# A change to a kernel

A Trainium2 kernel in Tile for eight cores. Each change is traced through the code before it is run; then its result is given, and at the end why.

## The inputs

From the reference program:

~~~python
D_MODEL = 1024
BATCH = 1
SEQ = 1024
DEPTH = 1
HEAD_DIM = 128
N_Q_HEADS = D_MODEL // HEAD_DIM
N_KV_HEADS = 2
D_ATTN = N_Q_HEADS * HEAD_DIM
D_KV = N_KV_HEADS * HEAD_DIM
WINDOW = 128
BLOCK = 128
ROPE_THETA = 10000.0
D_RNN = (5 * D_MODEL) // 4
RNN_BLOCK_W = 128
N_RNN_BLOCKS = D_RNN // RNN_BLOCK_W
CONV_W = 4
CONV_LEFT = 2
LRU_C = 8.0
N_DIRS = 2
ALPHA = (2.0 * DEPTH) ** 0.25
BETA = (8.0 * DEPTH) ** -0.25
LN_EPS = 1e-5
kernel_name = "hybrid_swa_rglru_deepnorm_encoder"
_drawn_inputs = setup_float32
def setup_float32(seed: int = 0) -> dict:
    key = jax.random.key(0)
    ks = jax.random.split(key, 20)
    total = 2 * D_ATTN + 2 * D_KV + 2 * D_RNN + 2 * D_MODEL
    f32 = jnp.float32
    x = jax.random.normal(ks[0], (BATCH, SEQ, D_MODEL), f32)
    col_scale = jnp.concatenate([
        jnp.ones((D_ATTN + D_KV,), f32),
        jnp.full((D_KV,), BETA, f32),
        jnp.ones((D_ATTN + 2 * D_RNN + 2 * D_MODEL,), f32)])
    w_in = jax.random.normal(ks[1], (DEPTH, D_MODEL, total), f32) * (D_MODEL ** -0.5) * col_scale
    b_in = 0.01 * jax.random.normal(ks[2], (DEPTH, total), f32)
    attn_sink = 0.5 * jax.random.normal(ks[3], (DEPTH, N_Q_HEADS), f32)
    conv_w = 0.5 * jax.random.normal(ks[4], (DEPTH, CONV_W, D_RNN), f32)
    conv_b = 0.01 * jax.random.normal(ks[5], (DEPTH, D_RNN), f32)
    gshape = (DEPTH, N_DIRS, N_RNN_BLOCKS, RNN_BLOCK_W, RNN_BLOCK_W)
    lru_wa = jax.random.normal(ks[6], gshape, f32) * (RNN_BLOCK_W ** -0.5)
    lru_ba = 0.01 * jax.random.normal(ks[7], (DEPTH, N_DIRS, D_RNN), f32)
    lru_wx = jax.random.normal(ks[8], gshape, f32) * (RNN_BLOCK_W ** -0.5)
    lru_bx = 0.01 * jax.random.normal(ks[9], (DEPTH, N_DIRS, D_RNN), f32)
    a_c = jax.random.uniform(ks[10], (DEPTH, N_DIRS, D_RNN), f32, 0.9, 0.999)
    a0 = a_c ** (1.0 / LRU_C)
    lru_lambda = jnp.log(a0) - jnp.log1p(-a0)
    w_branch_attn = jax.random.normal(ks[11], (DEPTH, D_ATTN, D_MODEL), f32) * (D_ATTN ** -0.5) * BETA
    w_branch_rnn = jax.random.normal(ks[12], (DEPTH, D_RNN, D_MODEL), f32) * (D_RNN ** -0.5) * BETA
    w_out = jax.random.normal(ks[13], (DEPTH, D_MODEL, D_MODEL), f32) * (D_MODEL ** -0.5) * BETA
    b_out = 0.01 * jax.random.normal(ks[14], (DEPTH, D_MODEL), f32)
    ln_gain = 1.0 + 0.02 * jax.random.normal(ks[15], (DEPTH, D_MODEL), f32)
    ln_bias = 0.02 * jax.random.normal(ks[16], (DEPTH, D_MODEL), f32)
    return {"x": x, "w_in": w_in, "b_in": b_in, "attn_sink": attn_sink,
            "conv_w": conv_w, "conv_b": conv_b, "lru_wa": lru_wa, "lru_ba": lru_ba,
            "lru_wx": lru_wx, "lru_bx": lru_bx, "lru_lambda": lru_lambda,
            "w_branch_attn": w_branch_attn, "w_branch_rnn": w_branch_rnn,
            "w_out": w_out, "b_out": b_out, "ln_gain": ln_gain, "ln_bias": ln_bias}
def setup_float32(seed=0):
    import zlib
    import numpy as np
    out = dict(_drawn_inputs(seed))
    spreads = {}
    factors = {'b_in': 6.366,
     'attn_sink': 22.57,
     'conv_b': 5.991,
     'lru_ba': 200.0,
     'lru_bx': 64.0,
     'w_branch_attn': 8.0,
     'b_out': 6.85,
     'ln_gain': 23.453,
     'ln_bias': 23.418}
    for name, (base, spread) in spreads.items():
        noise = np.random.default_rng([zlib.crc32(name.encode()), seed]).standard_normal(out[name].shape)
        drawn = base * np.exp(spread * noise) if base else spread * noise
        out[name] = __import__('jax').numpy.asarray(drawn.astype(out[name].dtype))
    for name, factor in factors.items():
        out[name] = (out[name] * factor).astype(out[name].dtype)
    return out
def setup_inputs():
    return {k: jnp.asarray(v).astype(jnp.bfloat16) for k, v in setup_float32(0).items()}
~~~

## The kernel

This version passes the check below. Parts that the changes do not touch are left out, as marked.

~~~python
import numpy as np
import ml_dtypes
import concourse.bass as bass
import concourse.tile as tile
from concourse import mybir
from concourse.libnrt import PhysicalAddress
from concourse.replica_groups import get_dma_mask_from_physical, logical_to_physical_core_id
AF = mybir.ActivationFunctionType
ALU = mybir.AluOpType
BF = mybir.dt.bfloat16
F32 = mybir.dt.float32
ENG = mybir.EngineType
ALPHA = 2.0 ** 0.25
SCALE = 128.0 ** -0.5
EPS = 1e-5
NEG = -1.0e30
NSEL = 216
def input_shard_spec():
    return {
        "attn_sink": (None, "hbm"),
        "conv_w": (None, None, "hbm"),
        "conv_b": (None, "hbm"),
# ... lines 23 to 30 left out
def _tables():
    half = 64
    inv = 10000.0 ** (-np.arange(half, dtype=np.float64) * (2.0 / 128.0))
    rope = np.zeros((4, 128, 2, 512), np.float32)
    mask = np.zeros((4, 128, 2, 384), np.float32)
# ... lines 36 to 39 left out
    small = np.zeros((4, 128, 128), np.float32)
# ... lines 41 to 56 left out
        mA = np.zeros((10, 4), np.float32)
# ... lines 58 to 70 left out
    ident = np.eye(128, dtype=np.float32)
    swap = np.roll(ident, 64, axis=1)
    sel = np.zeros((2, 128, NSEL), np.float32)
    for h in range(2):
# ... lines 75 to 79 left out
        for c, r in enumerate(brow):
            if c == 0:
                sel[h, r, 80:208] = 1.0
            else:
                sel[h, r, 207 + c] = 1.0
    return rope, mask, small, np.stack([ident, swap]), sel
def kernel(tc: tile.TileContext, ins: dict, outs: list) -> None:
    nc = tc.nc
    bf = ml_dtypes.bfloat16
    rope_np, mask_np, small_np, mats_np, sel_np = _tables()
    mask_np = -mask_np
# ... lines 91 to 93 left out
    mats_d = nc.inline_tensor(mats_np.astype(bf), name="matstab")
# ... lines 95 to 103 left out
    PS = bass.MemoryType.PSUM
    with tc.tile_pool(name="sb", bufs=1) as sb, tc.tile_pool(name="ps", bufs=6, space=PS) as ps, tc.tile_pool(name="tp", bufs=2, space=PS) as tpp, tc.tile_pool(name="wt", bufs=6) as wt_:
        ea_cm = tc.tile_pool(name="ea", bufs=1)
        ea = ea_cm.__enter__()
        warm = sb.tile([128, 1], F32, name="warm")
        c16 = sb.tile([128, 2], F32, name="c16")
# ... lines 110 to 112 left out
        junk = sb.tile([128, 512], BF, name="junk")
        nc.vector.memset(junk[:], 0.0)
        mats = sb.tile([128, 2, 128], BF, name="mats")
        nc.scalar.dma_start(out=mats[:], in_=mats_d[:, :, :].rearrange("m p f -> p m f"))
        ident = mats[:, 0, :]
        swap = mats[:, 1, :]
        idf = sb.tile([128, 128], F32, name="idf")
        xin = wt_.tile([128, 4, 1024], BF, name="xin", tag="w")
# ... lines 121 to 123 left out
        hx = ea.tile([3, 1024], BF, name="hx")
# ... lines 125 to 129 left out
        prow = sb.tile([111, 128], BF, name="prow")
        sel = sb.tile([128, NSEL], BF, name="sel")
# ... lines 132 to 136 left out
        def wload(name, col0, width, off, pieces=1):
            t = wt_.tile([128, 8, width], BF, name=name, tag="w")
            st_ = 8 // pieces
            for i in range(pieces):
                nc.sync.dma_start(out=t[:, i * st_:(i + 1) * st_, :], in_=w3[:, i * st_:(i + 1) * st_, bass.ds(off + col0, width)])
            return t
        wxr = wt_.tile([128, 8, 640], BF, name="wxr", tag="w")
# ... lines 144 to 149 left out
        small = sb.tile([128, 128], F32, name="small")
        nc.sync.dma_start(out=small[:], in_=small_d[bass.ds(g, 1), :, :].rearrange("o p f -> p (o f)"))
        wlru = ea.tile([128, 2, 2, 5, 128], BF, name="wlru")
# ... lines 153 to 158 left out
        wkk = sb.tile([128, 8, 128], BF, name="wkk")
        nc.sync.dma_start(out=wkk[:], in_=w3[:, :, bass.ds(h * 128 + 1024, 128)])
        wq = wload("wq", 0, 512, h * 512)
        rope = ea.tile([128, 2, 512], BF, name="rope")
        nc.sync.dma_start(out=rope[:], in_=rope_d[bass.ds(g, 1)].rearrange("o p a f -> p (o a) f"))
        wv = sb.tile([128, 8, 128], BF, name="wv")
        nc.sync.dma_start(out=wv[:], in_=w3[:, :, bass.ds(h * 128 + 1280, 128)])
        wma = wload("wma", 5120, 512, h * 512)
        mask = sb.tile([128, 2, 384], BF, name="mask")
        nc.sync.dma_start(out=mask[:], in_=mask_d[bass.ds(g, 1)].rearrange("o p a f -> p (o a) f"))
        sink = sb.tile([128, 4], F32, name="sink")
        sinkb = sb.tile([128, 4], BF, name="sinkb")
# ... lines 171 to 174 left out
        wba = wt_.tile([128, 4, 1024], BF, name="wba", tag="w")
        wbr = wt_.tile([128, 5, 1024], BF, name="wbr", tag="w")
        nc.sync.dma_start(out=wbr[:], in_=ins["w_branch_rnn"][0].rearrange("(k p) c -> p k c", p=128))
        nc.sync.dma_start(out=wba[:], in_=ins["w_branch_attn"][0].rearrange("(k p) c -> p k c", p=128))
        def late_loads():
            xres = lp.tile([128, 1024], BF, name="xres")
            gb = lp.tile([128, 3, 1024], BF, name="gb")
            nc.sync.dma_start(out=xres[:], in_=xs[bass.ds(pid * 128, 128), :])
            for i, nm_ in ((2, "b_out"), (0, "ln_gain"), (1, "ln_bias")):
                nc.sync.dma_start(out=gb[:, i, :], in_=ins[nm_][:, :].to_broadcast([128, 1024]))
            wo = []
            for c in range(2):
                t = wt_.tile([128, 8, 512], BF, name="wo%d" % c, tag="w")
                nc.sync.dma_start(out=t[:], in_=ins["w_out"][0].rearrange("(k p) c -> p k c", p=128)[:, :, c * 512:(c + 1) * 512])
                wo.append(t)
            return xres, gb, wo
        rc = sb.tile([20, 4, 128], F32, name="rc")
        smg = sb.tile([128, 2, 2, 2, 512], BF, name="smg")
        mrx = sb.tile([128, 1024], BF, name="mrx")
        yb = [sb.tile([128, 8, w_], BF, name="yb%d" % i_) for i_, w_ in enumerate((512, 512))]
        nc.gpsimd.memset(rc[:], 0.0)
        ones = sb.tile([111, 128], BF, name="ones")
        nc.gpsimd.memset(ones[:], 1.0)
        brow = sb.tile([111, 2, 512], BF, name="brow")
        for i in range(2):
            nc.gpsimd.tensor_mul(brow[:, i, :].rearrange("p (c f) -> p c f", c=4), prow[:, :].rearrange("p (o f) -> p o f", o=1).to_broadcast([111, 4, 128]), sel[0:111, 208 + i * 4:212 + i * 4].rearrange("p (c o) -> p c o", o=1).to_broadcast([111, 4, 128]))
        def psum():
            return ps.tile([128, 512], F32, name="acc", tag="acc")
        with tc.collective(replica_groups=[list(range(8))], shared_outs=[rc[:], smg[:], mrx[:], yb[0][:], yb[1][:]], sems=9) as cc:
            s_c, s_m, s_x, *s_y = cc.sems
            def send(arm, to, dst, src, sem):
                base = arm.logical - arm.logical % 8
                phys = logical_to_physical_core_id(base + to, arm.node_id_4)
                pa = PhysicalAddress.from_phys(phys, node_id=arm.node_id_4)
                m = get_dma_mask_from_physical(arm.pa.phys, phys)
                cc.remote_dma(dst, src, remote_sem=sem, pid=pa.pnc, routing_id=pa.rid, dma_engine_mask=m)
                return bin(m).count("1")
            ms = tc.manual_schedule(engines={ENG.PE, ENG.Activation, ENG.DVE, ENG.Pool})
            ms.__enter__()
            def spin(n):
                wp = tpp.tile([128, 512], F32, name="wp", tag="pt")
                for i in range(n):
                    nc.tensor.matmul(wp[:], lhsT=junk[:, 0:128], rhs=junk[:], start=True, stop=True)
            spin(7)
            xT = sb.tile([128, 8, 512], BF, name="xT")
            def xtrans(b):
                pt = tpp.tile([128, 8, 128], BF, name="pt", tag="pt")
                for k in range(8):
                    nc.tensor.transpose(pt[:, k, :], xin[:, b, k * 128:(k + 1) * 128], ident)
                lo_, hi_ = {0: (0, 126), 1: (128, 256), 2: (256, 384), 3: (385, 512)}[b]
                nc.vector.tensor_copy(xT[:, :, lo_:hi_], pt[:, :, lo_ - b * 128:hi_ - b * 128])
# ... lines 226 to 228 left out
            ph = ps.tile([128, 8, 4], BF, name="ph", tag="acc")
# ... lines 230 to 234 left out
            def xr_mm(k, n):
                nc.tensor.matmul(acc[n][:, 0:259], lhsT=wxr[:, k, n * 128:(n + 1) * 128], rhs=xT[:, k, 126:385], start=(k == 0), stop=(k == 7))
# ... lines 237 to 239 left out
            pp = tpp.tile([128, 80], F32, name="pp", tag="pt")
            nc.tensor.matmul(pp[:], lhsT=prow[:, :], rhs=sel[0:111, 0:80], start=True, stop=True)
            par = sb.tile([128, 80], F32, name="par")
            nc.vector.tensor_copy(par[:], pp[:])
            lam = par[:, 64:74]
            n4 = sb.tile([128, 10], F32, name="n4")
            lt = sb.tile([128, 10], F32, name="lt")
            lr = sb.tile([128, 10], F32, name="lr")
# ... lines 248 to 251 left out
            diag = ea.tile([128, 20, 128], BF, name="diag", tag="dq")
            for n in range(5):
                for jj in range(4):
                    c = jj * 5 + n
                    if n < 3:
                        nc.vector.tensor_scalar(diag[:, c, :], ident, par[:, 24 + c:25 + c], None, op0=ALU.mult)
                    else:
                        nc.scalar.activation(diag[:, c, :], ident, AF.Copy, scale=par[:, 24 + c:25 + c])
            phalf = sb.tile([128, 80], F32, name="phalf")
            bqs = sb.tile([128, 4], F32, name="bqs")
            nc.gpsimd.tensor_scalar(phalf[:], par[:], 0.5, None, op0=ALU.mult)
            nc.gpsimd.tensor_scalar(bqs[:], par[:, 0:4], -SCALE, None, op0=ALU.mult)
            nc.gpsimd.tensor_scalar(lr[:], lam, -1.0, 0.0, op0=ALU.mult, op1=ALU.max)
# ... lines 265 to 270 left out
            xr = ea.tile([128, 5, 260], BF, name="xr")
            for n in range(5):
# ... lines 273 to 275 left out
                nc.gpsimd.tensor_scalar(xr[:, n, 0:2], xr[:, n, 0:2], small[:, 0:1], None, op0=ALU.mult)
                nc.gpsimd.tensor_scalar(xr[:, n, 258:259], xr[:, n, 258:259], small[:, 1:2], None, op0=ALU.mult)
            xc = ea.tile([128, 5, 256], BF, name="xc")
            for n in range(5):
                pc = psum()
                for jj in range(4):
                    nc.tensor.matmul(pc[:, 0:256], lhsT=diag[:, jj * 5 + n, :], rhs=xr[:, n, jj:jj + 256], start=(jj == 0), stop=(jj == 3))
                nc.scalar.activation(xc[:, n, :], pc[:, 0:256], AF.Identity, bias=par[:, 19 + n:20 + n])
            a = sb.tile([128, 10, 256], F32, name="a")
            hs = sb.tile([128, 10, 256], BF, name="hs")
            tsum = sb.tile([128, 10], F32, name="tsum")
            wu = sb.tile([128, 10, 256], BF, name="wu")
            a2 = ea.tile([128, 10, 256], F32, name="a2")
            sq_ = ea.tile([128, 20, 128], BF, name="sq", tag="dq")
            sq = sq_[:].rearrange("p (n a) f -> p n (a f)", a=2)
            cs = sb.tile([128, 20], F32, name="cs")
            zero = sb.tile([128, 1], BF, name="zero")
            nc.gpsimd.memset(zero[:], 0.0)
            gts = {}
            def gate(d, n):
                u = d * 5 + n
                pg = psum()
                nc.tensor.matmul(pg[:, 0:256], lhsT=wlru[:, 0, d, n, :], rhs=xc[:, n, :], start=True, stop=True)
                nc.tensor.matmul(pg[:, 256:512], lhsT=wlru[:, 1, d, n, :], rhs=xc[:, n, :], start=True, stop=True)
                tr = ea.tile([128, 256], F32, name="tr", tag="tr", bufs=3)
                nc.scalar.activation(tr[:], pg[:, 0:256], AF.Tanh, scale=0.5, bias=phalf[:, 44 + u:45 + u], accum_out=tsum[:, u:u + 1])
                ti = ea.tile([128, 256], F32, name="ti", tag="ti", bufs=3)
                nc.scalar.activation(ti[:], pg[:, 256:512], AF.Tanh, scale=0.5, bias=phalf[:, 54 + u:55 + u])
                nc.gpsimd.tensor_scalar(a[:, u, :], tr[:], 1.0, n4[:, u:u + 1], op0=ALU.add, op1=ALU.mult)
                gts[u] = ti
            def gate_u(d, n):
                u = d * 5 + n
                nc.vector.scalar_tensor_tensor(wu[:, u, :], gts[u][:], 1.0, xc[:, n, :], op0=ALU.add, op1=ALU.mult)
            def scan(u, init):
                sl = slice(None) if u < 5 else slice(None, None, -1)
                nc.vector.tensor_tensor_scan(hs[:, u, sl], a[:, u, sl], wu[:, u, sl], init, op0=ALU.mult, op1=ALU.add)
            kT = sb.tile([128, 512], BF, name="kT")
            qT = sb.tile([128, 4, 256], BF, name="qT")
            kb_ = ea.tile([128, 512], BF, name="kb")
            qb_ = ea.tile([128, 4, 256], BF, name="qb")
            v = sb.tile([128, 4, 128], BF, name="v")
            hold = {}
            def k_proj():
                pk = psum()
                for k in range(8):
                    nc.tensor.matmul(pk[:], lhsT=wkk[:, k, :], rhs=xT[:, k, :], start=(k == 0), stop=(k == 7))
                hold["k"] = pk
            def k_evac():
                nc.vector.tensor_scalar(kb_[:], hold["k"][:], par[:, 4:5], None, op0=ALU.add)
            def k_swap():
                pk2 = psum()
                nc.tensor.matmul(pk2[:], lhsT=swap, rhs=kb_[:], start=True, stop=True)
                hold["k2"] = pk2
            def k_rope():
                pk2 = hold["k2"]
                t1 = ea.tile([128, 512], BF, name="rt1", tag="rt1", bufs=2)
                t2 = ea.tile([128, 512], BF, name="rt2", tag="rt2", bufs=2)
                nc.vector.tensor_mul(t1[:], kb_[:], rope[:, 0, :])
                nc.vector.tensor_mul(t2[:], pk2[:], rope[:, 1, :])
                nc.vector.tensor_add(kT[:], t1[:], t2[:])
            def v_proj():
                pv = psum()
                for b in range(4):
                    for k in range(8):
                        nc.tensor.matmul(pv[:, b * 128:(b + 1) * 128], lhsT=xT[:, k, b * 128:(b + 1) * 128], rhs=wv[:, k, :], start=(k == 0), stop=False)
                    nc.tensor.matmul(pv[:, b * 128:(b + 1) * 128], lhsT=sel[0:111, 80:208], rhs=prow[:, :], start=False, stop=True)
                hold["v"] = pv
            def v_evac():
                nc.scalar.copy(v[:].rearrange("p b f -> p (b f)"), hold["v"][:])
            def q_proj(hp):
                pq = psum()
                for i in range(2):
                    hd = hp * 2 + i
                    for k in range(8):
                        nc.tensor.matmul(pq[:, i * 256:(i + 1) * 256], lhsT=wq[:, k, hd * 128:(hd + 1) * 128], rhs=xT[:, k, 128:384], start=(k == 0), stop=(k == 7))
                hold["q%d" % hp] = pq
            def q_evac(hp):
                pq = hold["q%d" % hp]
                for i in range(2):
                    hd = hp * 2 + i
                    nc.vector.tensor_scalar(qb_[:, hd, :], pq[:, i * 256:(i + 1) * 256], -SCALE, bqs[:, hd:hd + 1], op0=ALU.mult, op1=ALU.add)
            def q_swap(hp):
                pq2 = psum()
                nc.tensor.matmul(pq2[:], lhsT=swap, rhs=qb_[:, hp * 2:hp * 2 + 2, :], start=True, stop=True)
                hold["p%d" % hp] = pq2
            def q_rope(hp):
                pq2 = hold["p%d" % hp]
                t1 = ea.tile([128, 512], BF, name="rt1", tag="rt1", bufs=2)
                t2 = ea.tile([128, 512], BF, name="rt2", tag="rt2", bufs=2)
                cosb = rope[:, 0:1, 128:384].to_broadcast([128, 2, 256])
                sinb = rope[:, 1:2, 128:384].to_broadcast([128, 2, 256])
                (nc.gpsimd if hp else nc.vector).tensor_mul(t1[:].rearrange("p (a f) -> p a f", a=2), qb_[:, hp * 2:hp * 2 + 2, :], cosb)
                nc.vector.tensor_mul(t2[:].rearrange("p (a f) -> p a f", a=2), pq2[:].rearrange("p (a f) -> p a f", a=2), sinb)
                nc.vector.tensor_add(qT[:, hp * 2:hp * 2 + 2, :].rearrange("p a f -> p (a f)"), t1[:], t2[:])
            d0 = slice(0, 5)
            d1 = slice(5, 10)
            for n in range(5):
                gate(0, n)
            xtrans(0)
            xtrans(3)
            k_proj()
            for n in range(4):
                gate_u(0, n)
            gate(1, 0)
            gate(1, 1)
            k_evac()
            gate_u(0, 4)
# ... lines 383 to 410 left out
            q_rope(1)
            nc.scalar.activation(sq[:, d1, :], a2[:, d1, :], AF.Sqrt, bias=c16[:, 0:1])
            v_evac()
            def scans_a():
                nc.vector.tensor_mul(wu[:, d0, :], sq[:, d0, :], wu[:, d0, :])
                nc.gpsimd.tensor_mul(wu[:, d1, :], sq[:, d1, :], wu[:, d1, :])
                for u in range(10):
                    scan(u, 0.0)
                nc.vector.tensor_copy(cs[:, 10:15], hs[:, 0:5, 255])
                nc.vector.tensor_copy(cs[:, 15:20], hs[:, 5:10, 0])
            csT = sb.tile([20, 128], F32, name="csT")
            def carry_send():
                pcs = tpp.tile([20, 128], F32, name="pcs", tag="pt")
                nc.tensor.transpose(pcs[:], cs[:], idf[:])
                nc.vector.tensor_copy(csT[:], pcs[:])
            def carry_post():
                for arm in tc.SwitchCoreId([ENG.Pool], n=128):
                    r = arm.logical % 8
                    for t in range(4):
                        to = 2 * t + r % 2
                        if to != r:
                            send(arm, to, rc[:, r // 2, :], csT[:], s_c)
            sgr = sb.tile([128, 5, 256], BF, name="sgr")
            sga = sb.tile([128, 4, 256], BF, name="sga")
            def silu_mm(*units):
                pg = psum()
                for half, (wt, n, bcol, dst) in enumerate(units):
                    for k in range(8):
                        nc.tensor.matmul(pg[:, half * 256:half * 256 + 256], lhsT=wt[:, k, n * 128:(n + 1) * 128], rhs=xT[:, k, 128:384], start=(k == 0), stop=(k == 7))
                for half, (wt, n, bcol, dst) in enumerate(units):
                    nc.scalar.activation(dst[:, n, :], pg[:, half * 256:half * 256 + 256], AF.Silu, bias=par[:, bcol:bcol + 1])
            ur = [(wgr, n, 14 + n, sgr) for n in range(5)]
            ua = [(wga, n, 5 + n, sga) for n in range(4)]
            smine = sb.tile([128, 2, 2, 512], BF, name="smine")
            def sig(b, i):
                wt = (wma, wmr)[i]
                pm = psum()
                for k in range(8):
                    nc.tensor.matmul(pm[:], lhsT=xT[:, k, (1 + b) * 128:(2 + b) * 128], rhs=wt[:, k, :], start=(k == 0), stop=False)
                nc.tensor.matmul(pm[:], lhsT=ones[:], rhs=brow[:, i, :], start=False, stop=True)
                tm = sb.tile([128, 512], BF, name="tm", tag="tm", bufs=2)
                nc.scalar.activation(tm[:], pm[:], AF.Tanh, scale=0.5)
                nc.gpsimd.tensor_scalar(smine[:, b, i, :], tm[:], 0.5, 0.5, op0=ALU.mult, op1=ALU.add)
            ag = sb.tile([128, 4, 256], BF, name="ag")
            atn = {}
            def scores_init(b):
                nm = sb.tile([128, 4], F32, name="nm", tag="nm", bufs=2)
                rs = sb.tile([128, 4], F32, name="rs", tag="rs", bufs=2)
                es = sb.tile([128, 4], F32, name="es", tag="es", bufs=2)
                p = sb.tile([128, 4, 384], BF, name="p", tag="p", bufs=2)
                atn[b] = (p, rs, es, nm)
            def scores_mm(b):
                hold["s%d" % b] = []
                for hd in range(4):
                    s_ = psum()
                    nc.tensor.matmul(s_[:, 0:384], lhsT=qT[:, hd, b * 128:(b + 1) * 128], rhs=kT[:, b * 128:b * 128 + 384], start=True, stop=True)
                    hold["s%d" % b].append(s_)
            def softmax(b):
                p, rs, es, nm = atn[b]
                for hd in range(4):
                    s_ = hold["s%d" % b][hd]
                    sm = sb.tile([128, 384], F32, name="sm", tag="sm", bufs=3)
                    nc.vector.tensor_tensor_reduce(out=sm[:], in0=s_[:, 0:384], in1=mask[:, b, :], scale=1.0, scalar=sink[:, hd:hd + 1], op0=ALU.add, op1=ALU.min, accum_out=nm[:, hd:hd + 1])
                    nc.scalar.activation(p[:, hd, :], sm[:], AF.Exp, scale=-1.0, bias=nm[:, hd:hd + 1], accum_out=rs[:, hd:hd + 1])
                nc.vector.tensor_sub(es[:], nm[:], sink[:])
                nc.scalar.activation(es[:], es[:], AF.Exp)
            def norm(b):
                p, rs, es, nm = atn[b]
                nc.vector.tensor_add(rs[:], rs[:], es[:])
                nc.vector.reciprocal(rs[:], rs[:])
                dg = lp.tile([128, 4, 128], BF, name="dg", tag="dg", bufs=2)
                for hd in range(4):
                    nc.vector.tensor_scalar(dg[:, hd, :], ident, rs[:, hd:hd + 1], None, op0=ALU.mult)
                atn[b] = (p, dg)
            def attend(b):
                p, dg = atn[b]
                po = psum()
                pTs = []
                for kb in range(3):
                    pt = tpp.tile([128, 4, 128], F32, name="ptp", tag="pt")
                    for hd in range(4):
                        nc.tensor.matmul(pt[:, hd, :], lhsT=p[:, hd, kb * 128:(kb + 1) * 128], rhs=dg[:, hd, :], start=True, stop=True)
                    pT = lp.tile([128, 512], BF, name="pT", tag="pT", bufs=3)
                    nc.scalar.copy(pT[:], pt[:].rearrange("p a f -> p (a f)"))
                    pTs.append(pT)
                hold["po%d" % b] = (po, pTs)
            def attend2(b):
                po, pTs = hold["po%d" % b]
                for kb in range(3):
                    nc.tensor.matmul(po[:], lhsT=v[:, b + kb, :], rhs=pTs[kb][:], start=(kb == 0), stop=(kb == 2))
            def attend3(b):
                po, pTs = hold["po%d" % b]
                nc.vector.tensor_mul(ag[:, :, b * 128:(b + 1) * 128], po[:].rearrange("p (a f) -> p a f", a=4), sga[:, :, b * 128:(b + 1) * 128])
            def carry_wait():
                for arm in tc.SwitchCoreId([ENG.Pool], n=128):
                    r = arm.logical % 8
                    tot = 0
                    for t in range(4):
                        to = 2 * t + r % 2
                        if to != r:
                            phys = logical_to_physical_core_id(arm.logical - r + to, arm.node_id_4)
                            tot += bin(get_dma_mask_from_physical(phys, arm.pa.phys)).count("1")
                    cc.wait_inc(s_c, tot, acquire=[rc[:]])
            def carries():
                af = lp.tile([128, 10, 4], F32, name="af")
                ef = lp.tile([128, 10, 4], F32, name="ef")
                prc = tpp.tile([128, 4, 20], F32, name="prc", tag="pt")
                for t in range(4):
                    nc.tensor.transpose(prc[:, t, :], rc[:, t, :], idf[0:20, 0:20])
                nc.vector.tensor_mul(af[:], prc[:, :, 0:10].rearrange("p s k -> p k s"), small[:, 8:48].rearrange("p (k s) -> p k s", s=4))
                nc.vector.tensor_add(af[:], af[:], small[:, 48:88].rearrange("p (k s) -> p k s", s=4))
                nc.vector.tensor_mul(ef[:], prc[:, :, 10:20].rearrange("p s k -> p k s"), small[:, 88:128].rearrange("p (k s) -> p k s", s=4))
                caf = ca[:].rearrange("p k s -> p (k s)")
                aff = af[:].rearrange("p k s -> p (k s)")
                eff = ef[:].rearrange("p k s -> p (k s)")
                nc.vector.tensor_tensor_scan(caf[:, 0:20], aff[:, 0:20], eff[:, 0:20], 0.0, op0=ALU.mult, op1=ALU.add)
                nc.vector.tensor_tensor_scan(caf[:, 20:40][:, ::-1], aff[:, 20:40][:, ::-1], eff[:, 20:40][:, ::-1], 0.0, op0=ALU.mult, op1=ALU.add)
            def correct(n):
                scan(n, ca[:, n, 3:4])
                scan(5 + n, ca[:, 5 + n, 0:1])
                hb = lp.tile([128, 256], BF, name="hb", tag="hb", bufs=2)
                nc.vector.tensor_add(hb[:], hs[:, n, :], hs[:, 5 + n, :])
                nc.vector.tensor_mul(rT[:, n, :], hb[:], sgr[:, n, :])
            def smg_send(b):
                for arm in tc.SwitchCoreId([ENG.Pool], n=128):
                    r = arm.logical % 8
                    for to in (r, r ^ 1):
                        lb = 0 if b != to % 2 else 1
                        send(arm, to, smg[:, r % 2, lb].rearrange("p b c -> p (b c)"), smine[:, b].rearrange("p b c -> p (b c)"), s_m)
            def smg_wait():
                for arm in tc.SwitchCoreId([ENG.Pool], n=128):
                    r = arm.logical % 8
                    tot = 0
                    for to in (r, r ^ 1):
                        phys = logical_to_physical_core_id(arm.logical - r + to, arm.node_id_4)
                        tot += 2 * bin(get_dma_mask_from_physical(phys, arm.pa.phys)).count("1")
                    cc.wait_inc(s_m, tot, acquire=[smg[:]])
            nc.gpsimd.tensor_scalar(sink[:], sinkb[:], -1.0, None, op0=ALU.mult)
            sig(0, 0)
            scores_init(0)
            scores_mm(0)
            softmax(0)
            scans_a()
            sig(0, 1)
            sig(1, 0)
            scores_init(1)
            scores_mm(1)
            sig(1, 1)
            silu_mm(ur[0], ur[1])
            carry_send()
            carry_post()
            smg_send(0)
            smg_send(1)
            ea_cm.__exit__(None, None, None)
            lp_cm = tc.tile_pool(name="lp", bufs=1)
            lp = lp_cm.__enter__()
            ca = lp.tile([128, 10, 4], F32, name="ca")
            rT = lp.tile([128, 5, 256], BF, name="rT")
            xres, gb, wo = late_loads()
            norm(0)
            softmax(1)
            attend(0)
            silu_mm(ur[2], ur[3])
            norm(1)
            silu_mm(ur[4], ua[0])
            attend2(0)
            carry_wait()
            carries()
            attend(1)
            silu_mm(ua[1], ua[2])
            silu_mm(ua[3])
            attend2(1)
            for n in range(5):
                correct(n)
            attend3(0)
            attend3(1)
            smg_wait()
            xb = lp.tile([128, 1024], F32, name="xb")
            nc.gpsimd.tensor_scalar(xb[:], xres[:], ALPHA, None, op0=ALU.mult)
            nc.gpsimd.tensor_add(xb[:], xb[:], gb[:, 2, :])
            nc.scalar.activation(warm[:], c16[:, 0:1], AF.Sqrt)
            mp = lp.tile([128, 2, 1024], BF, name="mp")
            mAs = {}
            def off(lb):
                return first if lb == 0 else (first * (-1) + 128)
            def branch_r(lb, c):
                pR = psum()
                for k in range(5):
                    nc.tensor.matmul(pR[:], lhsT=rT[:, k, bass.ds(off(lb), 128)], rhs=wbr[:, k, c * 512:(c + 1) * 512], start=(k == 0), stop=(k == 4))
                mA = lp.tile([128, 512], BF, name="mA", tag="mA", bufs=4)
                nc.vector.tensor_mul(mA[:], pR[:], smg[:, c, lb, 1, :])
                mAs[lb, c] = mA
            def branch_a_mm(lb, c):
                pA = psum()
                for k in range(4):
                    nc.tensor.matmul(pA[:], lhsT=ag[:, k, bass.ds(off(lb), 128)], rhs=wba[:, k, c * 512:(c + 1) * 512], start=(k == 0), stop=(k == 3))
                return pA
            def branch_a(lb, c):
                pA = branch_a_mm(lb, c)
                mR = lp.tile([128, 512], BF, name="mR", tag="mR", bufs=2)
                nc.vector.tensor_mul(mR[:], pA[:], smg[:, c, lb, 0, :])
                nc.vector.tensor_add(mp[:, lb, c * 512:(c + 1) * 512], mAs[lb, c][:], mR[:])
            branch_r(0, 0)
            branch_r(0, 1)
            branch_a(0, 0)
            branch_a(0, 1)
            for arm in tc.SwitchCoreId([ENG.Pool], n=128):
                r = arm.logical % 8
                tot = send(arm, r ^ 1, mrx[:], mp[:, 0, :], s_x)
                cc.wait_inc(s_x, tot, acquire=[mrx[:]])
            branch_r(1, 0)
            branch_r(1, 1)
            pA = [branch_a_mm(1, c) for c in range(2)]
            for c in range(2):
                nc.vector.tensor_add(mAs[1, c][:], mAs[1, c][:], mrx[:, c * 512:(c + 1) * 512])
            spin(4)
            mT = lp.tile([128, 8, 128], BF, name="mT")
            pt = tpp.tile([128, 8, 128], BF, name="pt", tag="pt")
            for c in range(2):
                mR = lp.tile([128, 512], BF, name="mR", tag="mR", bufs=2)
                nc.vector.tensor_mul(mR[:], pA[c][:], smg[:, c, 1, 0, :])
                nc.vector.tensor_add(mp[:, 1, c * 512:(c + 1) * 512], mAs[1, c][:], mR[:])
                for k in range(4 * c, 4 * c + 4):
                    nc.tensor.transpose(pt[:, k, :], mp[:, 1, k * 128:(k + 1) * 128], ident)
            spin(4)
            nc.scalar.copy(mT[:, 0:4, :], pt[:, 0:4, :])
            nc.scalar.copy(mT[:, 4:8, :], pt[:, 4:8, :])
            z = lp.tile([128, 1024], F32, name="z")
            bn = lp.tile([128, 4, 6], F32, name="bn")
            for c in range(4):
                pz = psum()
                for k in range(8):
                    nc.tensor.matmul(pz[:, 0:256], lhsT=mT[:, k, :], rhs=wo[c // 2][:, k, (c % 2) * 256:(c % 2) * 256 + 256], start=(k == 0), stop=(k == 7))
                nc.vector.tensor_add(z[:, c * 256:(c + 1) * 256], xb[:, c * 256:(c + 1) * 256], pz[:, 0:256])
                nc.vector.bn_stats(bn[:, c, :], z[:, c * 256:(c + 1) * 256])
            mv = lp.tile([128, 2], F32, name="mv")
            nc.vector.bn_aggr(mv[:], bn[:])
            rstd = lp.tile([128, 2], F32, name="rstd")
            nc.scalar.activation(rstd[:, 0:1], mv[:, 1:2], AF.Sqrt, bias=c16[:, 1:2])
            nc.vector.reciprocal(rstd[:, 1:2], rstd[:, 0:1])
            nmr = lp.tile([128, 1], F32, name="nmr")
            nc.vector.tensor_scalar(nmr[:], mv[:, 0:1], rstd[:, 1:2], -1.0, op0=ALU.mult, op1=ALU.mult)
            cut = [slice(0, 512), slice(512, 1024)]
            zn = [lp.tile([128, 512], BF, name="zn%d" % c) for c in range(2)]
            y = [lp.tile([128, 512], BF, name="y%d" % c) for c in range(2)]
            nc.scalar.activation(zn[1][:], z[:, cut[1]], AF.Identity, scale=rstd[:, 1:2], bias=nmr[:])
            nc.vector.tensor_scalar(zn[0][:], z[:, cut[0]], mv[:, 0:1], rstd[:, 1:2], op0=ALU.subtract, op1=ALU.mult)
            for c in range(2):
                nc.vector.tensor_mul(zn[c][:], zn[c][:], gb[:, 0, cut[c]])
                nc.vector.tensor_add(y[c][:], zn[c][:], gb[:, 1, cut[c]])
            tier = (0, 0, 1, 1, 2, 2, 2, 2).__getitem__
# ... lines 662 to 681 left out
~~~

## The check

Each version is built for the chip and then run in the instruction-level simulator with its race detector on. The run must end, and the outputs must be finite and agree with the reference within bounds. A version can fail by a data race, a semaphore race, a deadlock, NaN or inf, wrong values, a read of memory that it has not written, or a refusal by the build. The simulator fills memory that was never written with NaN and refuses most reads of bytes that still belong to an earlier tile. Tile gives a tile its slot at its first write; tiles of one tag take their slots in the order in which the code first writes them, while other ready work may be reordered; a deadlock over slots is found when the kernel is built. The race detector takes semaphore waits and drains, with what follows from them, as order. Queue order serves between TensorE's matmuls and transposes, except in the row-tile case below; on another engine it does not order a compute instruction's write after an earlier compute instruction's read, whatever the distance. It also counts as data races, when nothing orders them, two engines on one PSUM bank and 32-partition quadrant, reads included; two matmuls from different row tiles of one tiling mode into one bank and quadrant; and two Pool instructions in which different Q7 cores both read or both write the same 16 partitions, the cores being counted from each operand's start partition. A wait on an engine's compute instruction covers its earlier compute instructions. Most reads of SBUF or PSUM bytes last written under another tensor's name are refused, padding included.

## Change 1, to the kernel above

~~~diff
--- before.py
+++ after.py
@@ -82,7 +82,9 @@
                 sel[h, r, 80:208] = 1.0
             else:
                 sel[h, r, 207 + c] = 1.0
-    return rope, mask, small, np.stack([ident, swap]), sel
+    ah = np.float32(ml_dtypes.bfloat16(ALPHA))
+    al = np.float32(ALPHA - float(ah))
+    return rope, mask, small, np.stack([ident, swap, ident * ah, ident * al]), sel
 def kernel(tc: tile.TileContext, ins: dict, outs: list) -> None:
     nc = tc.nc
     bf = ml_dtypes.bfloat16
@@ -112,8 +114,8 @@
         nc.scalar.activation(warm[:], c16[:, 0:1], AF.Exp)
         junk = sb.tile([128, 512], BF, name="junk")
         nc.vector.memset(junk[:], 0.0)
-        mats = sb.tile([128, 2, 128], BF, name="mats")
-        nc.scalar.dma_start(out=mats[:], in_=mats_d[:, :, :].rearrange("m p f -> p m f"))
+        mats = sb.tile([128, 4, 128], BF, name="mats")
+        nc.scalar.dma_start(out=mats[:, 0:2, :], in_=mats_d[0:2, :, :].rearrange("m p f -> p m f"))
         ident = mats[:, 0, :]
         swap = mats[:, 1, :]
         idf = sb.tile([128, 128], F32, name="idf")
@@ -178,16 +180,20 @@
         nc.sync.dma_start(out=wba[:], in_=ins["w_branch_attn"][0].rearrange("(k p) c -> p k c", p=128))
         def late_loads():
             xres = lp.tile([128, 1024], BF, name="xres")
-            gb = lp.tile([128, 3, 1024], BF, name="gb")
+            gb = lp.tile([128, 2, 1024], BF, name="gb")
+            bo = lp.tile([1, 1024], BF, name="bo")
+            nc.vector.memset(xres[:, 0:1], 0.0)
             nc.sync.dma_start(out=xres[:], in_=xs[bass.ds(pid * 128, 128), :])
-            for i, nm_ in ((2, "b_out"), (0, "ln_gain"), (1, "ln_bias")):
-                nc.sync.dma_start(out=gb[:, i, :], in_=ins[nm_][:, :].to_broadcast([128, 1024]))
+            nc.sync.dma_start(out=mats[:, 2:4, :], in_=mats_d[2:4, :, :].rearrange("m p f -> p m f"))
+            nc.sync.dma_start(out=bo[:], in_=ins["b_out"][:, :])
             wo = []
             for c in range(2):
                 t = wt_.tile([128, 8, 512], BF, name="wo%d" % c, tag="w")
                 nc.sync.dma_start(out=t[:], in_=ins["w_out"][0].rearrange("(k p) c -> p k c", p=128)[:, :, c * 512:(c + 1) * 512])
                 wo.append(t)
-            return xres, gb, wo
+            for i, nm_ in enumerate(("ln_gain", "ln_bias")):
+                nc.sync.dma_start(out=gb[:, i, :], in_=ins[nm_][:, :].to_broadcast([128, 1024]))
+            return xres, gb, bo, wo
         rc = sb.tile([20, 4, 128], F32, name="rc")
         smg = sb.tile([128, 2, 2, 2, 512], BF, name="smg")
         mrx = sb.tile([128, 1024], BF, name="mrx")
@@ -253,10 +259,7 @@
             for n in range(5):
                 for jj in range(4):
                     c = jj * 5 + n
-                    if n < 3:
-                        nc.vector.tensor_scalar(diag[:, c, :], ident, par[:, 24 + c:25 + c], None, op0=ALU.mult)
-                    else:
-                        nc.scalar.activation(diag[:, c, :], ident, AF.Copy, scale=par[:, 24 + c:25 + c])
+                    nc.vector.tensor_scalar(diag[:, c, :], ident, par[:, 24 + c:25 + c], None, op0=ALU.mult)
             phalf = sb.tile([128, 80], F32, name="phalf")
             bqs = sb.tile([128, 4], F32, name="bqs")
             nc.gpsimd.tensor_scalar(phalf[:], par[:], 0.5, None, op0=ALU.mult)
@@ -276,7 +279,7 @@
                 nc.gpsimd.tensor_scalar(xr[:, n, 0:2], xr[:, n, 0:2], small[:, 0:1], None, op0=ALU.mult)
                 nc.gpsimd.tensor_scalar(xr[:, n, 258:259], xr[:, n, 258:259], small[:, 1:2], None, op0=ALU.mult)
             xc = ea.tile([128, 5, 256], BF, name="xc")
-            for n in range(5):
+            def conv(n):
                 pc = psum()
                 for jj in range(4):
                     nc.tensor.matmul(pc[:, 0:256], lhsT=diag[:, jj * 5 + n, :], rhs=xr[:, n, jj:jj + 256], start=(jj == 0), stop=(jj == 3))
@@ -369,14 +372,21 @@
                 nc.vector.tensor_add(qT[:, hp * 2:hp * 2 + 2, :].rearrange("p a f -> p (a f)"), t1[:], t2[:])
             d0 = slice(0, 5)
             d1 = slice(5, 10)
-            for n in range(5):
-                gate(0, n)
+            conv(0)
+            conv(1)
+            for n in range(2, 5):
+                gate(0, n - 2)
+                conv(n)
+            gate_u(0, 0)
+            gate(0, 3)
+            gate_u(0, 1)
+            gate(0, 4)
+            gate_u(0, 2)
             xtrans(0)
             xtrans(3)
+            gate(1, 0)
+            gate_u(0, 3)
             k_proj()
-            for n in range(4):
-                gate_u(0, n)
-            gate(1, 0)
             gate(1, 1)
             k_evac()
             gate_u(0, 4)
@@ -411,9 +421,10 @@
             q_rope(1)
             nc.scalar.activation(sq[:, d1, :], a2[:, d1, :], AF.Sqrt, bias=c16[:, 0:1])
             v_evac()
-            def scans_a():
+            def wu_mul():
                 nc.vector.tensor_mul(wu[:, d0, :], sq[:, d0, :], wu[:, d0, :])
                 nc.gpsimd.tensor_mul(wu[:, d1, :], sq[:, d1, :], wu[:, d1, :])
+            def scans_a():
                 for u in range(10):
                     scan(u, 0.0)
                 nc.vector.tensor_copy(cs[:, 10:15], hs[:, 0:5, 255])
@@ -469,7 +480,7 @@
                 p, rs, es, nm = atn[b]
                 for hd in range(4):
                     s_ = hold["s%d" % b][hd]
-                    sm = sb.tile([128, 384], F32, name="sm", tag="sm", bufs=3)
+                    sm = sb.tile([128, 384], F32, name="sm", tag="sm", bufs=4)
                     nc.vector.tensor_tensor_reduce(out=sm[:], in0=s_[:, 0:384], in1=mask[:, b, :], scale=1.0, scalar=sink[:, hd:hd + 1], op0=ALU.add, op1=ALU.min, accum_out=nm[:, hd:hd + 1])
                     nc.scalar.activation(p[:, hd, :], sm[:], AF.Exp, scale=-1.0, bias=nm[:, hd:hd + 1], accum_out=rs[:, hd:hd + 1])
                 nc.vector.tensor_sub(es[:], nm[:], sink[:])
@@ -525,12 +536,14 @@
                 eff = ef[:].rearrange("p k s -> p (k s)")
                 nc.vector.tensor_tensor_scan(caf[:, 0:20], aff[:, 0:20], eff[:, 0:20], 0.0, op0=ALU.mult, op1=ALU.add)
                 nc.vector.tensor_tensor_scan(caf[:, 20:40][:, ::-1], aff[:, 20:40][:, ::-1], eff[:, 20:40][:, ::-1], 0.0, op0=ALU.mult, op1=ALU.add)
-            def correct(n):
+            hbs = {}
+            def rescan(n):
                 scan(n, ca[:, n, 3:4])
                 scan(5 + n, ca[:, 5 + n, 0:1])
-                hb = lp.tile([128, 256], BF, name="hb", tag="hb", bufs=2)
-                nc.vector.tensor_add(hb[:], hs[:, n, :], hs[:, 5 + n, :])
-                nc.vector.tensor_mul(rT[:, n, :], hb[:], sgr[:, n, :])
+                hbs[n] = lp.tile([128, 256], BF, name="hb", tag="hb", bufs=3)
+                nc.gpsimd.tensor_add(hbs[n][:], hs[:, n, :], hs[:, 5 + n, :])
+            def rnn_out(n):
+                nc.vector.tensor_mul(rT[:, n, :], hbs[n][:], sgr[:, n, :])
             def smg_send(b):
                 for arm in tc.SwitchCoreId([ENG.Pool], n=128):
                     r = arm.logical % 8
@@ -550,99 +563,114 @@
             scores_init(0)
             scores_mm(0)
             softmax(0)
-            scans_a()
+            wu_mul()
             sig(0, 1)
-            sig(1, 0)
             scores_init(1)
             scores_mm(1)
+            softmax(1)
+            scans_a()
+            sig(1, 0)
+            smg_send(0)
             sig(1, 1)
+            smg_send(1)
             silu_mm(ur[0], ur[1])
             carry_send()
             carry_post()
-            smg_send(0)
-            smg_send(1)
             ea_cm.__exit__(None, None, None)
             lp_cm = tc.tile_pool(name="lp", bufs=1)
             lp = lp_cm.__enter__()
             ca = lp.tile([128, 10, 4], F32, name="ca")
             rT = lp.tile([128, 5, 256], BF, name="rT")
-            xres, gb, wo = late_loads()
+            xres, gb, bo, wo = late_loads()
             norm(0)
-            softmax(1)
+            norm(1)
+            silu_mm(ur[2], ur[3])
             attend(0)
-            silu_mm(ur[2], ur[3])
-            norm(1)
             silu_mm(ur[4], ua[0])
-            attend2(0)
             carry_wait()
             carries()
             attend(1)
             silu_mm(ua[1], ua[2])
+            attend2(0)
             silu_mm(ua[3])
             attend2(1)
-            for n in range(5):
-                correct(n)
-            attend3(0)
-            attend3(1)
             smg_wait()
-            xb = lp.tile([128, 1024], F32, name="xb")
-            nc.gpsimd.tensor_scalar(xb[:], xres[:], ALPHA, None, op0=ALU.mult)
-            nc.gpsimd.tensor_add(xb[:], xb[:], gb[:, 2, :])
             nc.scalar.activation(warm[:], c16[:, 0:1], AF.Sqrt)
             mp = lp.tile([128, 2, 1024], BF, name="mp")
             mAs = {}
+            pA = {}
+            pR = {}
             def off(lb):
                 return first if lb == 0 else (first * (-1) + 128)
-            def branch_r(lb, c):
-                pR = psum()
-                for k in range(5):
-                    nc.tensor.matmul(pR[:], lhsT=rT[:, k, bass.ds(off(lb), 128)], rhs=wbr[:, k, c * 512:(c + 1) * 512], start=(k == 0), stop=(k == 4))
+            def branch_a(lb, c):
+                pA[lb, c] = psum()
+                for k in range(4):
+                    nc.tensor.matmul(pA[lb, c][:], lhsT=ag[:, k, bass.ds(off(lb), 128)], rhs=wba[:, k, c * 512:(c + 1) * 512], start=(k == 0), stop=(k == 3))
+            def merge_a(lb, c):
                 mA = lp.tile([128, 512], BF, name="mA", tag="mA", bufs=4)
-                nc.vector.tensor_mul(mA[:], pR[:], smg[:, c, lb, 1, :])
+                nc.vector.tensor_mul(mA[:], pA[lb, c][:], smg[:, c, lb, 0, :])
                 mAs[lb, c] = mA
-            def branch_a_mm(lb, c):
-                pA = psum()
-                for k in range(4):
-                    nc.tensor.matmul(pA[:], lhsT=ag[:, k, bass.ds(off(lb), 128)], rhs=wba[:, k, c * 512:(c + 1) * 512], start=(k == 0), stop=(k == 3))
-                return pA
-            def branch_a(lb, c):
-                pA = branch_a_mm(lb, c)
+            def merge_r(lb, c):
                 mR = lp.tile([128, 512], BF, name="mR", tag="mR", bufs=2)
-                nc.vector.tensor_mul(mR[:], pA[:], smg[:, c, lb, 0, :])
+                nc.vector.tensor_mul(mR[:], pR[lb, c][:], smg[:, c, lb, 1, :])
                 nc.vector.tensor_add(mp[:, lb, c * 512:(c + 1) * 512], mAs[lb, c][:], mR[:])
-            branch_r(0, 0)
-            branch_r(0, 1)
-            branch_a(0, 0)
-            branch_a(0, 1)
+            blocks = [(lb, c) for lb in range(2) for c in range(2)]
+            rescan(0)
+            rescan(1)
+            rnn_out(0)
+            attend3(0)
+            rescan(2)
+            rnn_out(1)
+            attend3(1)
+            for lb, c in blocks:
+                branch_a(lb, c)
+            rescan(3)
+            rnn_out(2)
+            merge_a(0, 0)
+            rescan(4)
+            rnn_out(3)
+            merge_a(0, 1)
+            merge_a(1, 0)
+            rnn_out(4)
+            merge_a(1, 1)
+            for lb, c in blocks:
+                pR[lb, c] = psum()
+            for k in range(5):
+                for lb, c in blocks:
+                    nc.tensor.matmul(pR[lb, c][:], lhsT=rT[:, k, bass.ds(off(lb), 128)], rhs=wbr[:, k, c * 512:(c + 1) * 512], start=(k == 0), stop=(k == 4))
+            for c in range(2):
+                merge_r(0, c)
             for arm in tc.SwitchCoreId([ENG.Pool], n=128):
                 r = arm.logical % 8
                 tot = send(arm, r ^ 1, mrx[:], mp[:, 0, :], s_x)
                 cc.wait_inc(s_x, tot, acquire=[mrx[:]])
-            branch_r(1, 0)
-            branch_r(1, 1)
-            pA = [branch_a_mm(1, c) for c in range(2)]
+            cols = [slice(0, 512), slice(512, 768), slice(768, 1024)]
+            pz = [psum() for _ in range(3)]
+            for c in range(3):
+                w_ = cols[c].stop - cols[c].start
+                nc.tensor.matmul(pz[c][:, 0:w_], lhsT=mats[:, 2, :], rhs=xres[:, cols[c]], start=True, stop=False)
+                nc.tensor.matmul(pz[c][:, 0:w_], lhsT=mats[:, 3, :], rhs=xres[:, cols[c]], start=False, stop=False)
+                nc.tensor.matmul(pz[c][:, 0:w_], lhsT=ones[0:1, :], rhs=bo[:, cols[c]], start=False, stop=False)
+            mT = lp.tile([128, 8, 128], BF, name="mT")
+            pts = [tpp.tile([128, 4, 128], F32, name="ptm", tag="pt") for _ in range(2)]
             for c in range(2):
-                nc.vector.tensor_add(mAs[1, c][:], mAs[1, c][:], mrx[:, c * 512:(c + 1) * 512])
-            spin(4)
-            mT = lp.tile([128, 8, 128], BF, name="mT")
-            pt = tpp.tile([128, 8, 128], BF, name="pt", tag="pt")
+                merge_r(1, c)
+                for k in range(4):
+                    nc.tensor.matmul(pts[c][:, k, :], lhsT=mp[:, 1, (4 * c + k) * 128:(4 * c + k + 1) * 128], rhs=ident, start=True, stop=False)
             for c in range(2):
-                mR = lp.tile([128, 512], BF, name="mR", tag="mR", bufs=2)
-                nc.vector.tensor_mul(mR[:], pA[c][:], smg[:, c, 1, 0, :])
-                nc.vector.tensor_add(mp[:, 1, c * 512:(c + 1) * 512], mAs[1, c][:], mR[:])
-                for k in range(4 * c, 4 * c + 4):
-                    nc.tensor.transpose(pt[:, k, :], mp[:, 1, k * 128:(k + 1) * 128], ident)
-            spin(4)
-            nc.scalar.copy(mT[:, 0:4, :], pt[:, 0:4, :])
-            nc.scalar.copy(mT[:, 4:8, :], pt[:, 4:8, :])
-            z = lp.tile([128, 1024], F32, name="z")
-            bn = lp.tile([128, 4, 6], F32, name="bn")
-            for c in range(4):
-                pz = psum()
+                for k in range(4):
+                    nc.tensor.matmul(pts[c][:, k, :], lhsT=mrx[:, (4 * c + k) * 128:(4 * c + k + 1) * 128], rhs=ident, start=False, stop=True)
+                if c == 0:
+                    nc.vector.tensor_copy(mT[:, 0:4, :], pts[c][:])
+                else:
+                    nc.scalar.copy(mT[:, 4:8, :], pts[c][:])
+            bn = lp.tile([128, 3, 6], F32, name="bn")
+            for c in range(3):
+                w_ = cols[c].stop - cols[c].start
+                o_ = cols[c].start % 512
                 for k in range(8):
-                    nc.tensor.matmul(pz[:, 0:256], lhsT=mT[:, k, :], rhs=wo[c // 2][:, k, (c % 2) * 256:(c % 2) * 256 + 256], start=(k == 0), stop=(k == 7))
-                nc.vector.tensor_add(z[:, c * 256:(c + 1) * 256], xb[:, c * 256:(c + 1) * 256], pz[:, 0:256])
-                nc.vector.bn_stats(bn[:, c, :], z[:, c * 256:(c + 1) * 256])
+                    nc.tensor.matmul(pz[c][:, 0:w_], lhsT=mT[:, k, :], rhs=wo[c and 1][:, k, o_:o_ + w_], start=False, stop=(k == 7))
+                nc.vector.bn_stats(bn[:, c, :], pz[c][:, 0:w_])
             mv = lp.tile([128, 2], F32, name="mv")
             nc.vector.bn_aggr(mv[:], bn[:])
             rstd = lp.tile([128, 2], F32, name="rstd")
@@ -653,8 +681,9 @@
             cut = [slice(0, 512), slice(512, 1024)]
             zn = [lp.tile([128, 512], BF, name="zn%d" % c) for c in range(2)]
             y = [lp.tile([128, 512], BF, name="y%d" % c) for c in range(2)]
-            nc.scalar.activation(zn[1][:], z[:, cut[1]], AF.Identity, scale=rstd[:, 1:2], bias=nmr[:])
-            nc.vector.tensor_scalar(zn[0][:], z[:, cut[0]], mv[:, 0:1], rstd[:, 1:2], op0=ALU.subtract, op1=ALU.mult)
+            for c in (1, 2):
+                nc.scalar.activation(zn[1][:, c * 256 - 256:c * 256], pz[c][:, 0:256], AF.Identity, scale=rstd[:, 1:2], bias=nmr[:])
+            nc.vector.tensor_scalar(zn[0][:], pz[0][:], mv[:, 0:1], rstd[:, 1:2], op0=ALU.subtract, op1=ALU.mult)
             for c in range(2):
                 nc.vector.tensor_mul(zn[c][:], zn[c][:], gb[:, 0, cut[c]])
                 nc.vector.tensor_add(y[c][:], zn[c][:], gb[:, 1, cut[c]])
~~~

### Trace

1. Hunks in order.
 - `_tables`: four matrices instead of two; the new ones are `ident * ah` and `ident * al`.
 - `mats`: [128, 4, 128], with slices 0:2 loaded early.
 - `late_loads`: `gb` shrinks to two rows, `bo` [1, 1024] is new, `xres` gets a memset, `mats[:, 2:4]` is loaded, and `gb` is loaded after `wo`.
 - `diag`: all on VectorE.
 - `conv(n)` becomes a function, interleaved with `gate`, and `gate_u` with the later `gate` calls (tags `acc`, `tr`, `ti`).
 - `scans_a` splits off `wu_mul`; `sm` has 4 bufs.
 - `correct` becomes `rescan` (Pool add into `hb`, 3 bufs) and `rnn_out`.
 - Main order: `softmax(1)` and both `smg_send` calls come earlier; `xb` is gone.
 - Merge: `pA` and `pR` in four `acc` banks each, attention first.
 - Tail: `pz` holds three banks with residual and bias by matmul; `pts` holds two `pt` banks that add `mp` and `mrx` by matmul; both `spin(4)` calls and `z` are gone; `bn` has 3 chunks; normalisation reads PSUM.

2. `mats_d[0:2]` and `mats_d[2:4]` together cover the four stacked matrices. `ident` and `swap` read slices 0 and 1, written by the first DMA; slices 2 and 3 are written by the SP DMA before `lhsT=mats[:, 2, :]`, and Tile tracks that dependency. Values: `ah + al` approximates ALPHA closely, products accumulate in fp32, and a diagonal stationary gives ALPHA * xres. The arithmetic holds.

3. Does `bo` meet legal operands? `lhsT=ones[0:1, :]` is [1, 128] and `rhs=bo[:, cols[c]]` is [1, w]; both start at partition 0, and the output is [128, w]. `ones` is set to 1.0 on Pool, so b_out is added to every row. Could K=1 be a row tile conflicting with its K=128 neighbours in the bank? The rule concerns different row tiles of one tiling mode; only one such tile, at row 0, is used here. No second row tile exists.

4. Convolution order. `conv(0)`, `conv(1)`, then n=2: `gate(0,0)`, `conv(2)`; n=3: `gate(0,1)`, `conv(3)`; n=4: `gate(0,2)`, `conv(4)`. Each gate reads an `xc[:, n]` already written. `ti` has 3 slots: units 0, 1, 2 fill them; `gate_u(0,0)` precedes `gate(0,3)`, `gate_u(0,1)` precedes `gate(0,4)`, `gate_u(0,2)` precedes `gate(1,0)`, and `gate_u(0,3)` precedes `gate(1,1)`. The fourth to seventh writers therefore find released slots, with no reader behind its waiter. `gate_u(0, 4)` still follows, before the unprinted lines 383 to 410, which cannot be followed.

5. Scores. `sig(0,0)` takes one `acc` bank, `scores_mm(0)` four, `sig(0,1)` the sixth. `scores_mm(1)` takes slots freed by ScalarE's tanh and VectorE's `softmax(0)`, both earlier in their queues. `softmax(1)` touches no `lp` tile, so preceding the opening of `lp` is harmless. `sm` grows by 1536 bytes per partition while `z`, `xb` and one `gb` row leave; a total cannot be formed because allocations are left out.

6. Sends. `smg_send(0)` reads `smine[:, 0]`, completed by `sig(0,0)` and `sig(0,1)`. `smg_send(1)` follows `sig(1,1)`. Sources are written on Pool and the dependencies are tracked; the semaphore total in `smg_wait` is unchanged, two sends from each of two cores. Pool's `carry_wait` comes after every core's `carry_post`, and `smg_wait` after both sends, so no core waits for something a peer places behind the same wait.

7. Rescan. `hbs[n]` has 3 slots; `rescan(3)` reuses slot 0 after `rnn_out(0)`, `rescan(4)` slot 1 after `rnn_out(1)`. Pool adds two SBUF bf16 slices, legal for it. All five `rT[:, n]` are written before the `pR` matmuls.

8. PSUM slots in the merge. `po0` and `po1` are read by `attend3` before `branch_a`. Four `pA` plus two `pR` fill six slots; the remaining `pR` wait on `merge_a`, whose inputs do not depend on `pR`. Then four `pR` plus two `pz`; `pz[2]` waits on `merge_r(0, 0)`, which needs only `pR[0, 0]`. No cycle. The `pR` groups interleave over k, but each is a separate [128, 512] F32 tile, 2048 bytes, one bank. Their `start=(k == 0)` clears only their own bank.

9. Does the same hold for `pts`? `tpp.tile([128, 4, 128], F32)` is 4*128*4 = 2048 bytes: one bank holds four groups, k=0 to 3 at columns 0-127, 128-255, 256-383, 384-511. First pass: `rhs=ident, start=True, stop=False`, for k=0..3. The Trainium skill's PSUM page states that a first matmul with its start flag clears the written bits of the whole 2 KiB bank on the quadrants it writes, not just its own columns. All 128 partitions are written here.
 - k=0: bits cleared, columns 0-127 set.
 - k=1: whole bank cleared, columns 128-255 set; 0-127 now clear.
 - k=2: only 256-383 set.
 - k=3: only 384-511 set.
 Data of all four remain.

10. Second pass, c=0: `lhsT=mrx[:, ...], rhs=ident, start=False, stop=True`. k=0 finds columns 0-127 clear, so it overwrites `mp` with `mrx` and sets bits. k=1 and k=2 do likewise. k=3 finds its bits set and adds correctly. Does anything between restore the bits? For c=1 the first pass targets `pts[1]`, another bank; the `pz` matmuls are in `acc` banks; VectorE does not change the bits. For c=1, blocks 4, 5, 6 lose the sum and 7 keeps it. Nothing repairs it: `mT` is copied from `pts[c]`, so six of eight 128-row blocks hold only the peer's part. The old code added `mrx` on VectorE and transposed a finished sum.

11. Size of the error. The peer sends `mp[:, 0, :]`, its partial over its own head and channel half; this core's `mp[:, 1]` is the other partial. Losing one of two comparable partials in 3/4 of the w_out contraction, with `w_branch_attn` scaled by 8 and `ln_gain` by 23.453, moves outputs far beyond rounding. Every value read is finite and written, so neither NaN nor an unwritten read arises.

12. Remaining tail. `pz` groups each have one start in their own bank, with later matmuls `start=False`; columns 0:w agree. `wo[c and 1]` with `o_` = 0, 0, 256 selects 0-511, 512-767, 768-1023. The reads of `pz[0]` by VectorE and `pz[1]`, `pz[2]` by ScalarE are in different banks. Chunk sizes 512, 256, 256 go to `bn_aggr`; the Trainium skill does not say how counts weigh there, and the verdict does not need it.

13. Ranking: the `pts` fault is certain on every schedule, since TensorE's matmuls run in program order; no race, deadlock or build fault was found ahead of it. The builder has no stated check against open groups, and the chip raises no error. The version should run to its end and fail the comparison with finite, wrong outputs.

Verdict before the run: it gives wrong values (chance of passing: 4 in 100).

### Result

The version deadlocked.

~~~text
concourse.bass_interp.DeadlockException: Deadlock detected!
Tile pT_1896 (needed by I-1897, InstTensorCopy from kernel.py::505) is waiting for a slot of tag 'pT' (without tag= or offset=, a tile's tag is its name) of pool 'lp' (bufs=3); all of that tag's slots are held by pT_1714, pT_1721, pT_1728.
Tile ptp_1905 (needed by I-1906, InstMatmult from kernel.py::503) is waiting for a slot of tag 'pt' of pool 'tp' (bufs=2); all of that tag's slots are held by ptp_1891, ptp_1898.
If the tiles on a line above must be live at the same time, raise bufs= for their tag or give some of them another tag.
Core 0, ins I-1904, InstTensorCopy from kernel.py::505 deadlocked waiting for instruction I-1897, InstTensorCopy from kernel.py::505 to start in instruction I-1904
Core 0, ins I-1907, InstMatmult from kernel.py::503 deadlocked waiting for instruction I-1906, InstMatmult from kernel.py::503 to start in instruction I-1907
Core 0, ins I-1908, InstMatmult from kernel.py::503 deadlocked waiting for instruction I-1907, InstMatmult from kernel.py::503 to start in instruction I-1908
Core 0, ins I-1911, InstTensorCopy from kernel.py::505 deadlocked waiting for instruction I-1907, InstMatmult from kernel.py::503 to complete in instruction I-1911
Core 0, ins I-1911, InstTensorCopy from kernel.py::505 deadlocked waiting for instruction I-1909, InstMatmult from kernel.py::503 to complete in instruction I-1911
Core 0, ins I-1911, InstTensorCopy from kernel.py::505 deadlocked waiting for instruction I-1906, InstMatmult 
~~~

## Trying a fix

The message, which is cut at its end, names `attend(1)`. `pT_1714`, `pT_1721` and `pT_1728` are the three tiles of `attend(0)`, read only by `attend2(0)`. The first copy of `attend(1)`, I-1897, needs a fourth, `pT_1896`. So `ptp_1891` and `ptp_1898` stay unread, and I-1906, the third block's first matmul, finds no `pt` slot for `ptp_1905`. The change moved `attend2(0)` behind `attend(1)` and `silu_mm(ua[1], ua[2])`, so on TensorE the release stands behind the waiter. Six `pT` tiles are live at once: `bufs=6` supplies them and keeps the new order, unlike moving `attend2(0)` back. Step 10's open groups in `pts` remain a second fault: four starts clear one bank's bits. Only k=0 may start; later blocks overwrite cleared columns.

~~~diff
--- before.py
+++ after.py
@@ -502,5 +502,5 @@
                     for hd in range(4):
                         nc.tensor.matmul(pt[:, hd, :], lhsT=p[:, hd, kb * 128:(kb + 1) * 128], rhs=dg[:, hd, :], start=True, stop=True)
-                    pT = lp.tile([128, 512], BF, name="pT", tag="pT", bufs=3)
+                    pT = lp.tile([128, 512], BF, name="pT", tag="pT", bufs=6)
                     nc.scalar.copy(pT[:], pt[:].rearrange("p a f -> p (a f)"))
                     pTs.append(pT)
@@ -657,5 +657,5 @@
                 merge_r(1, c)
                 for k in range(4):
-                    nc.tensor.matmul(pts[c][:, k, :], lhsT=mp[:, 1, (4 * c + k) * 128:(4 * c + k + 1) * 128], rhs=ident, start=True, stop=False)
+                    nc.tensor.matmul(pts[c][:, k, :], lhsT=mp[:, 1, (4 * c + k) * 128:(4 * c + k + 1) * 128], rhs=ident, start=(k == 0), stop=False)
             for c in range(2):
                 for k in range(4):
~~~

With six slots no copy in `attend(1)` waits for `attend2(0)`, so both `pt` slots return. The 3072 added bytes per partition are less than `z`, `xb` and the third `gb` row gave back, even with `bo`, `hb`, `sm` and `mats` larger. One start per `pts` bank leaves later columns clear for overwriting, then `mrx` adds. Remaining risks are the unequal chunks in `bn_aggr`, the one-row bias matmul and left-out lines; they weigh moderately. Chance of passing: 82 in 100.

The patched version stopped with an error in the simulator.

~~~text
concourse.bass_interp.WorkerFailure: Worker process crashed during simulation: 3 (exit code 1), 4 (exit code 1), 5 (exit code 1), 7 (exit code 1)
Worker 3 raised RuntimeError: I-2450: start=False matmul into ptm_2433 outside an open accumulation group in that PSUM bank (none started, already stopped, or the data belongs to another group): missing start=True?
(The other workers' errors are in this exception's `raised`, and on stderr.)
~~~

### A second try, on top of the first

The slot deadlock is gone, and the patch for the second fault fell short. The simulator refuses I-2450, a `start=False` matmul into `ptm_2433`, the first `pts` tile. Counting on from 2433 and 2434 for the two tiles, `merge_r(1, 0)` takes 2435 to 2437, its four matmuls 2438 to 2441, `merge_r(1, 1)` 2442 to 2444 and its four 2445 to 2448. The peer's pass begins at 2449, so I-2450 is its k=1. The first pass was accepted with one start; then k=0 of the `mrx` pass carried `stop=True` and closed the bank's only group, while k=1 to 3 were still to add. The change's line stops four groups, the first try opened one. One group needs its stop on the last matmul only, `stop=(k == 3)`, in both tiles.

~~~diff
--- before.py
+++ after.py
@@ -660,5 +660,5 @@
             for c in range(2):
                 for k in range(4):
-                    nc.tensor.matmul(pts[c][:, k, :], lhsT=mrx[:, (4 * c + k) * 128:(4 * c + k + 1) * 128], rhs=ident, start=False, stop=True)
+                    nc.tensor.matmul(pts[c][:, k, :], lhsT=mrx[:, (4 * c + k) * 128:(4 * c + k + 1) * 128], rhs=ident, start=False, stop=(k == 3))
                 if c == 0:
                     nc.vector.tensor_copy(mT[:, 0:4, :], pts[c][:])
~~~

Each `pts` bank now holds one group: started by `mp` at k=0, stopped by `mrx` at k=3, with seven matmuls after the start that overwrite clear columns or add to set ones. The copies into `mT` come after the stop. The `pz` groups already have one start and one stop per bank. The stop flag changes no value, so the remaining risks are the uneven chunks in `bn_aggr` and a later fault that the crash hid. Chance of passing: 85 in 100.

The patched version passed the check.

The pass confirms that six `pT` slots end the slot deadlock, and that each `pts` bank, run as one group from the first `mp` matmul to the last `mrx` matmul, gives outputs within bounds; the patched version was not run on a chip. The patch cures both faults. It gives up 3072 bytes per partition and none of the new order. No run tested a hunk alone, and the form with four starts was never simulated.

## Why change 1 failed

A tag's slot is released only after its tile's readers, and `tc.manual_schedule` keeps TensorE in code order. The passing kernel had the same `bufs=3` and two `pt` banks; its order, `attend2(0)` before `attend(1)`, protected it. The build of the failing version stopped during ordering, so no program existed.

The second fault's rule is from the Trainium skill's PSUM page: a start clears the written bits of the whole bank on the quadrants written, and a matmul without it overwrites where the bit is clear and adds where it is set. The old tail summed `mrx` on VectorE before its transposes, so no sum was left open in a shared bank.

The stop is another matter. On the chip that page gives it no observable effect; the simulator closes the bank's group at it and refuses a later matmul without a start, as the run of the first try showed. So the second try's line by itself only satisfies the simulator's check; what a chip needs of the two tail edits is `start=(k == 0)`.

The trace in hindsight. The trace predicted wrong values. Step 1 summed up the main order without listing that `attend2(0)` moved behind `attend(1)`, and no step visited that place. Step 8 closed "No cycle" after walking only the `acc` slots of the merge, and step 13 repeated that no deadlock was found. Its statement that the version should run to its end was false.

Step 6 treated `carry_wait` and `smg_wait` as waits in the Pool queue. A default `cc.wait_inc` only declares a coming count; it holds no engine itself, and this core's later accesses to the acquired buffers wait. Its conclusion did not need that argument.

The second fault, steps 9 and 10, holds by the PSUM rule, but its wrong values were never seen, since the build stopped first. The patched version does not have it: `start=(k == 0)` clears each bank once. The trace weighed the starts alone; that the simulator also refuses a later matmul without a start once a stop has closed the bank's group showed only in the run of the first try.

To carry over. When a change moves a producer of a rotating tag ahead of the consumer of that tag's earlier tiles on an engine kept in program order, count the live tiles against `bufs`, and follow the blocked writer through the other tags it holds, here `pt`. When sums in disjoint columns of one PSUM bank, on the same quadrants, are left open together, no later start may clear the bits of an open sum; one way is a start on the bank's first matmul alone. For the simulator, put the stop on its last matmul alone.
